# A change to a kernel

A Trainium2 kernel in Tile. Each change is traced through the code before it is run; then its result is given, and at the end why.

## The inputs

From the reference program:

~~~python
D_MODEL = 1024
BATCH = 1
SEQ = 2048
DEPTH = 1
D_MIX = D_MODEL
ATTN_WIDTH = D_MIX // 2
SSM_WIDTH = D_MIX - ATTN_WIDTH
QK_NOPE_DIM = 128
QK_ROPE_DIM = 64
V_HEAD_DIM = 128
N_ATTN_HEADS = ATTN_WIDTH // V_HEAD_DIM
Q_RANK = D_MODEL // 4
KV_RANK = D_MODEL // 8
ROPE_THETA = 10000.0
Q_BLOCK = 128
SSM_GROUP_CH = 16
SSM_GROUPS = SSM_WIDTH // SSM_GROUP_CH
SSM_STATE = 64
DT_MIN = 1e-3
DT_MAX = 1e-1
EPS = 1e-6
SPLITS = (Q_RANK, KV_RANK, QK_ROPE_DIM, ATTN_WIDTH, SSM_WIDTH, SSM_WIDTH)
D_IN = sum(SPLITS)
kernel_name = "hymba_mla_s5_sandwich_encoder"
_drawn_inputs = setup_inputs
def setup_inputs(seed: int = 0) -> dict:
    key = jax.random.key(seed)
    ks = jax.random.split(key, 24)
    f32 = jnp.float32
    L, G, P, H = DEPTH, SSM_GROUPS, SSM_STATE, SSM_GROUP_CH
    def nrm(k, shape, std):
        return jax.random.normal(k, shape, f32) * std
    def gain(k, n):
        return 1.0 + 0.05 * jax.random.normal(k, (L, n), f32)
    x = jax.random.normal(ks[0], (BATCH, SEQ, D_MODEL), f32)
    inc = jax.random.randint(ks[1], (BATCH, SEQ), 1, 3, dtype=jnp.int32)
    positions = jnp.cumsum(inc, axis=1, dtype=jnp.int32) - 1
    n_idx = jnp.arange(P, dtype=f32)
    lam_re = -0.5 + 0.01 * jax.random.normal(ks[2], (L, 2, G, P), f32)
    lam_im = math.pi * n_idx + 0.01 * jax.random.normal(ks[3], (L, 2, G, P), f32)
    log_dt = jax.random.uniform(ks[4], (L, 2, G), f32, math.log(DT_MIN), math.log(DT_MAX))
    return {
        "x": x,
        "positions": positions,
        "pre_norm_g": gain(ks[5], D_MODEL),
        "w_in": nrm(ks[6], (L, D_MODEL, D_IN), D_MODEL ** -0.5),
        "q_norm_g": gain(ks[7], Q_RANK),
        "w_uq": nrm(ks[8], (L, Q_RANK, N_ATTN_HEADS * (QK_NOPE_DIM + QK_ROPE_DIM)), Q_RANK ** -0.5),
        "kv_norm_g": gain(ks[9], KV_RANK),
        "w_ukv": nrm(ks[10], (L, KV_RANK, N_ATTN_HEADS * (QK_NOPE_DIM + V_HEAD_DIM)), KV_RANK ** -0.5),
        "attn_out_g": gain(ks[11], ATTN_WIDTH),
        "s5_lam_re": lam_re,
        "s5_lam_im": lam_im,
        "s5_log_dt": log_dt,
        "s5_b_re": nrm(ks[12], (L, 2, G, P, H), (2.0 * H) ** -0.5),
        "s5_b_im": nrm(ks[13], (L, 2, G, P, H), (2.0 * H) ** -0.5),
        "s5_c_re": nrm(ks[14], (L, 2, G, H, P), (2.0 * P) ** -0.5),
        "s5_c_im": nrm(ks[15], (L, 2, G, H, P), (2.0 * P) ** -0.5),
        "s5_d": nrm(ks[16], (L, SSM_WIDTH), 1.0),
        "w_glu": nrm(ks[17], (L, SSM_WIDTH, SSM_WIDTH), SSM_WIDTH ** -0.5),
        "b_glu": nrm(ks[18], (L, SSM_WIDTH), 0.02),
        "ssm_out_g": gain(ks[19], SSM_WIDTH),
        "w_out": nrm(ks[20], (L, D_MIX, D_MODEL), D_MIX ** -0.5),
        "post_norm_g": gain(ks[21], D_MODEL),
    }
def setup_inputs(seed=0):
    import zlib
    import numpy as np
    out = dict(_drawn_inputs(seed))
    spreads = {}
    factors = {'s5_lam_re': 200.0,
     'b_glu': 8.0,
     'ssm_out_g': 9.221,
     'q_norm_g': 4.24,
     'attn_out_g': 4.163,
     's5_log_dt': 22.216,
     's5_b_re': 29.328,
     's5_b_im': 29.008,
     's5_c_re': 29.104,
     's5_c_im': 29.056,
     's5_lam_im': 8.0}
    for name, (base, spread) in spreads.items():
        noise = np.random.default_rng([zlib.crc32(name.encode()), seed]).standard_normal(out[name].shape)
        drawn = base * np.exp(spread * noise) if base else spread * noise
        out[name] = __import__('jax').numpy.asarray(drawn.astype(out[name].dtype))
    for name, factor in factors.items():
        out[name] = (out[name] * factor).astype(out[name].dtype)
    return out
~~~

## The kernel

This version passes the check below. Parts that the changes do not touch are left out, as marked.

~~~python
import math
from contextlib import ExitStack
import numpy as np
import concourse.bass as bass
import concourse.tile as tile
from concourse import mybir
from concourse.masks import make_identity
from concourse._compat import with_exitstack
F32 = mybir.dt.float32
F32R = mybir.dt.float32r
BF16 = mybir.dt.bfloat16
I32 = mybir.dt.int32
AF = mybir.ActivationFunctionType
ALU = mybir.AluOpType
AX = mybir.AxisListType
PSUM = bass.MemoryType.PSUM
DRAM = bass.MemoryType.DRAM
P = 128
SEQ = 2048
DM = 1024
KD = DM // P
NT = SEQ // P
NH = 4
QR = 256
ROPE = 64
HALF = ROPE // 2
NZ = 448
NG = 32
GH = 16
T = 8
NC = SEQ // T
EPS = 1e-6
SCALE = (128 + 64) ** -0.5
MAGIC = 1.5 * 2.0 ** 23
TWO_PI = 2.0 * math.pi
# ... lines 36 to 41 left out
GELU_C = math.sqrt(2.0 / math.pi)
GELU_A = 0.044715
BUDGET = 1800
MANUAL = {mybir.EngineType.PE, mybir.EngineType.Activation, mybir.EngineType.DVE, mybir.EngineType.Pool, mybir.EngineType.SP}
def f32(a):
    return a.bitcast(F32)
class Metered:
    def __init__(self, eng):
        self.eng, self.n = eng, 0
    def __getattr__(self, name):
        f = getattr(self.eng, name)
        def call(out, *a, **k):
            self.n += 60 + math.prod(out.shape[1:])
            return f(out, *a, **k)
        return call
class Scratch:
    def __init__(self, pool, shape, tag):
        self.pool, self.shape, self.tag = pool, list(shape), tag
    def __call__(self):
        n = math.prod(self.shape[1:])
        t = self.pool.tile([P, 32 if n <= 32 else 512], F32, tag=self.tag, name=self.tag)[:, :n]
        return t.rearrange("p (a b) -> p a b", b=self.shape[2]) if len(self.shape) == 3 else t
def reduce_angle(eng, sc, out, ang):
    k = sc()
    eng.tensor_scalar(k, ang, 1.0 / TWO_PI, MAGIC, ALU.mult, ALU.add)
    eng.tensor_scalar(k, k, MAGIC, None, ALU.subtract)
    yield
    eng.scalar_tensor_tensor(out, k, -PI_1, ang, ALU.mult, ALU.add)
    for c in (PI_2, PI_3, PI_4):
        yield
        eng.scalar_tensor_tensor(out, k, -c, out, ALU.mult, ALU.add)
    yield
# ... lines 74 to 95 left out
def exp_of(eng, sc, pool, out, x):
# ... lines 97 to 108 left out
    e = pool.tile(sc.shape, I32, tag="expi", name="expi")
# ... lines 110 to 113 left out
def bc(ap, dims):
    return ap.to_broadcast(dims)
@with_exitstack
def tile_hymba(ctx, tc, x, pos, inv_freq, pre_g, w_in, q_g, w_uqT, w_uqr, kv_g, w_ukT, w_uv, attn_g,
# ... lines 118 to 121 left out
    V, A, G, PE, SP = nc.vector, nc.scalar, nc.gpsimd, nc.tensor, nc.sync
    xv = x.rearrange("(c s) d -> s c d", s=NT)
    ov = out.rearrange("(c s) d -> s c d", s=NT)
    dram = ctx.enter_context(tc.tile_pool(name="dram", bufs=1, space=DRAM))
    con = ctx.enter_context(tc.tile_pool(name="con", bufs=1))
    sm = ctx.enter_context(tc.tile_pool(name="sm", bufs=4))
    u_d = dram.tile([8, NG // 4, 2, 4 * GH, P], F32, tag="u_d", name="u_d")
    g_d = dram.tile([NT, P, 8, P], F32, tag="g_d", name="g_d")
    z_d = dram.tile([NT, P, NZ], F32, tag="z_d", name="z_d")
    o_d = dram.tile([NT, P, NH, P], F32, tag="o_d", name="o_d")
    y_d = dram.tile([8, NG // 4, 2, 4 * GH, P], F32, tag="y_d", name="y_d")
    k_d = dram.tile([NG, GH, 2 * T + 1, GH], F32, tag="k_d", name="k_d")
    ident = con.tile([P, P], F32, tag="ident", name="ident")
    make_identity(nc, ident)
    nhalf = con.tile([P, 4], F32, tag="nhalf", name="nhalf")
    G.memset(nhalf, -0.5)
    kvg = con.tile([P, 1], F32, tag="kvg", name="kvg")
    kvgs = con.tile([P, 1], F32, tag="kvgs", name="kvgs")
    qg = con.tile([P, 2], F32, tag="qg", name="qg")
    qgs = con.tile([P, 2], F32, tag="qgs", name="qgs")
    preg = con.tile([P, KD], F32, tag="preg", name="preg")
    def small_consts():
        SP.dma_start(kvg, kv_g)
        V.tensor_scalar(kvgs, kvg, SCALE, None, ALU.mult)
        SP.dma_start(qg, q_g)
        V.tensor_scalar(qgs, qg, SCALE, None, ALU.mult)
    def rsqrt_of(ss, n, scale, eps=EPS):
        v = sm.tile([P, n], F32, tag=f"rv{n}", name="rv")
        r = sm.tile([P, n], F32, tag=f"rr{n}", name="rr")
        V.tensor_scalar(v, ss, scale, eps, ALU.mult, ALU.add)
        G.tensor_tensor(r, v, nhalf[:, :n], ALU.pow)
        return r
    def split(hi, lo, src, scale=None):
        if scale is None:
            A.activation(hi, src, AF.Copy)
            V.tensor_tensor(lo, src, f32(hi), ALU.subtract)
        else:
            A.activation(hi, src, AF.Copy, scale=scale)
            V.scalar_tensor_tensor(lo, src, scale, f32(hi), ALU.mult, ALU.subtract)
    def mm3(ps, ahi, alo, bhi, blo, first, last):
        PE.matmul(ps, ahi, bhi, start=first, stop=False)
        PE.matmul(ps, ahi, blo, start=False, stop=False)
        PE.matmul(ps, alo, bhi, start=False, stop=last)
    midp = ctx.enter_context(tc.tile_pool(name="mid", bufs=1, side="right"))
    ropec = midp.tile([P, NT, HALF], F32, tag="ropec", name="ropec")
    ropes = midp.tile([P, NT, 2, HALF], F32, tag="ropes", name="ropes")
# ... lines 168 to 173 left out
    tab_d = dram.tile([P, NG // 4, 4 * n_tab], F32, tag="tab_d", name="tab_d")
    ph1, ph1a, ph1b, ph1g = (ExitStack() for _ in range(4))
    def pool(st, name, bufs, **kw):
        return st.enter_context(tc.tile_pool(name=name, bufs=bufs, reuse_waits="tile", **kw))
    wp = {"z": pool(ph1a, "wpa", 1)}
    wp["u"] = wp["z"]
    stg = pool(ph1, "stg", 8, side="right")
    jp = pool(ph1, "jp", 1, side="right")
    hp = pool(ph1, "hp", 1, side="right")
    hh = hp.tile([P, KD, 2, P], F32R, tag="hh", name="hh")
    hl = hp.tile([P, KD, 2, P], F32R, tag="hl", name="hl")
    wp["gs"] = pool(ph1, "wpc", 1, side="right")
    wp["ga"] = pool(ph1g, "wpb", 1, side="right")
    s5t = pool(ph1g, "s5t", 7, side="right")
    xp = pool(ph1b, "xp", 2, side="right")
    s5p = pool(ph1b, "s5p", 1, side="right")
    psT = pool(ph1, "psT", 2, space=PSUM)
    psZ = pool(ph1, "psZ", 5, space=PSUM)
    psK = pool(ph1, "psK", 1, space=PSUM)
    BLK = [("z", 0, NZ), ("u", 960, 512), ("ga", 448, 512), ("gs", 1472, 512)]
    wh, wl = {}, {}
    def load_raw(nm, c0, n, k):
        ring, tag = (stg, "st") if k % 4 == 3 else (s5t, "sc")
        raw = ring.tile([P, 512], F32, tag=tag, name=f"raw_{nm}{k}")
        SP.dma_start(raw[:, :n], w_in[k * P:(k + 1) * P, c0:c0 + n])
        return raw
    def split_w(nm, n, k, raw):
        if nm not in wh:
            wh[nm] = wp[nm].tile([P, KD, n], F32R, tag=f"wh_{nm}", name=f"wh_{nm}")
            wl[nm] = wp[nm].tile([P, KD, n], F32R, tag=f"wl_{nm}", name=f"wl_{nm}")
        split(wh[nm][:, k, :], wl[nm][:, k, :], raw[:, :n], preg[:, k:k + 1])
    def load_w(nm, c0, n, ks=range(KD)):
        for k in ks:
            split_w(nm, n, k, load_raw(nm, c0, n, k))
    def load_x(s):
        xt = xp.tile([P, DM], F32, tag="xt", name=f"xt{s}")
        SP.dma_start(xt, xv[s])
        return xt
    def norm_x(xt):
        junk = jp.tile([P, DM], BF16, tag="junk", name="junk")
        ss = sm.tile([P, 1], F32, tag="ss", name="ss")
        A.activation(junk, xt, AF.Square, accum_out=ss)
        r = rsqrt_of(ss, 1, 1.0 / DM)
        V.tensor_scalar(xt, xt, r, None, ALU.mult)
    def turn(xt, t):
        pts = []
        for j in range(2):
            pt = psT.tile([P, 4, P], F32, tag="pt", name="pt")
            for k in range(4):
                PE.transpose(pt[:, k, :], xt[:, (4 * j + k) * P:(4 * j + k + 1) * P], ident)
            pts.append(pt)
        for j in range(2):
            split(hh[:, 4 * j:4 * j + 4, t, :], hl[:, 4 * j:4 * j + 4, t, :], pts[j])
    def gemm(nm, n, t, between=None):
        ps = psZ.tile([P, 512], F32, tag="z", name=f"z_{nm}")
        for k in range(KD):
            if k == 5 and between:
                between()
            mm3(ps[:, :n], hh[:, k, t, :], hl[:, k, t, :], wh[nm][:, k, :], wl[nm][:, k, :], k == 0, k == KD - 1)
        return ps
    def do_z(s, between=None):
        ps = gemm("z", NZ, s % 2, between)
        z = stg.tile([P, 512], F32, tag="st", name="zst")
        A.activation(z[:, :NZ], ps[:, :NZ], AF.Copy)
        junk = jp.tile([P, DM], BF16, tag="junk", name="junk")
        ss = sm.tile([P, 2], F32, tag="ss2", name="ss2")
        A.activation(junk[:, :256], z[:, 0:256], AF.Square, accum_out=ss[:, 0:1])
        A.activation(junk[:, 256:384], z[:, 256:384], AF.Square, accum_out=ss[:, 1:2])
        v = sm.tile([P, 2], F32, tag="rv2", name="rv")
        r = sm.tile([P, 2], F32, tag="rr2", name="rr")
# ... lines 244 to 249 left out
    def gemm_t(nm, half):
        ps = psZ.tile([P, 2, 2, P], F32, tag="z", name=f"z_{nm}")
        for j in range(2):
            w = slice((2 * half + j) * P, (2 * half + j + 1) * P)
            for k in range(KD):
                mm3(ps[:, j].rearrange("p t c -> p (t c)"), wh[nm][:, k, w], wl[nm][:, k, w],
                    hh[:, k].rearrange("p t c -> p (t c)"), hl[:, k].rearrange("p t c -> p (t c)"), k == 0, k == KD - 1)
        return ps
    def do_u(s, half):
        ps = gemm_t("u", half)
        st = stg.tile([P, 2, 2, P], F32, tag="st", name="ust")
        A.activation(st, ps, AF.Copy)
        a, s8 = divmod(s, 8)
        for q in range(4):
            A.dma_start(u_d[s8:s8 + 2, 4 * half + q, a].rearrange("t p c -> p t c"),
                         st[(q % 2) * 64:(q % 2) * 64 + 64, q // 2])
    def do_gate(s, nm, half, k):
        ps = gemm_t(nm, half)
        t = stg.tile([P, 2, 2, P], F32, tag="tt", name="tt", bufs=2)
        A.activation(t, ps, AF.Tanh, scale=0.5)
        st = stg.tile([P, 2, 2, P], F32, tag="st", name="gst")
        V.scalar_tensor_tensor(st, t, 1.0, ps, ALU.add, ALU.mult)
        for j in range(2):
            SP.dma_start(g_d[s + j, :, k:k + 2, :], st[:, :, j, :])
    VM = Metered(V)
    def rope_tables():
        pi = s5p.tile([P, NT], I32, tag="pi", name="pi")
        pf = s5p.tile([P, NT], F32, tag="pf", name="pf")
        SP.dma_start(pi, pos)
        V.tensor_copy(pf, pi)
        inv = s5p.tile([P, HALF], F32, tag="inv", name="inv")
        SP.dma_start(inv, bc(inv_freq, [P, HALF]))
        sc = Scratch(s5t, [P, NT, HALF], "sc")
# ... lines 283 to 288 left out
    def s5_params():
        e = VM
        sc = Scratch(s5t, [P, NG], "scs")
        def new(tag, m=1):
            return s5p.tile([P, NG] + ([m] if m > 1 else []), F32, tag=tag, name=tag)
        def store(nm, ap):
            o, m = F[nm]
            G.dma_start(tab_d[:, :, o:o + 4 * m], ap.rearrange("p (q g) m -> p q (g m)", g=4))
        def neg(src, m):
            t_ = Scratch(s5t, [P, NG, m], "sc")()
            e.tensor_scalar(t_, src, -1.0, None, ALU.mult)
            return t_
# ... lines 301 to 346 left out
        tt = new("pwt", T // 2)
# ... lines 348 to 376 left out
        idx = {nm: s5p.tile([P, 16], F32, tag="idx" + nm, name="idx") for nm in "ab"}
# ... lines 378 to 450 left out
        pc = psK.tile([P, 4, P], F32, tag="k", name="pc")
# ... lines 452 to 458 left out
        dsk = s5p.tile([P, 4], F32, tag="dsk", name="dsk")
# ... lines 460 to 474 left out
    def tables():
        yield from rope_tables()
        yield from s5_params()
    gen = tables()
    def wait_steps(n):
        for _ in range(n):
            VM.n += BUDGET
            yield
    def step():
        VM.n -= BUDGET
        while VM.n < 0 and next(gen, "end") != "end":
            pass
    def blocks(s):
        pair = [(do_u, (s, 0)), (do_u, (s, 1)), (do_gate, (s, "ga", 0, 0)), (do_gate, (s, "ga", 1, 2)),
                (do_gate, (s, "gs", 0, 4)), (do_gate, (s, "gs", 1, 6))]
        x1 = xs[1]
        z0, z1 = [(do_z, (s, (lambda: turn(x1, 1)) if s <= 2 else None))], [(do_z, (s + 1,))]
        for f, a in z0 + z1 + pair if s in (0, NT - 2) else z0 + pair + z1:
            f(*a)
            yield
    def absorbed():
        uq = [s5t.tile([P, 512], F32, tag="sc", name=f"uqT{j}") for j in range(2)]
        ukT = s5t.tile([P, 512], F32, tag="sc", name="ukT")
        for j in range(2):
            SP.dma_start(uq[j], w_uqT[:, j * 512:(j + 1) * 512])
        SP.dma_start(ukT, w_ukT)
        yield
        pws = []
        for k in range(2):
            pw = psZ.tile([P, 512], F32, tag="z", name="pw")
            for h in range(NH):
                o = (h % 2) * 256 + k * P
                PE.matmul(pw[:, h * P:(h + 1) * P], uq[h // 2][:, o:o + P], ukT[:, h * P:(h + 1) * P], start=True, stop=True)
            pws.append(pw)
        yield
        raw = stg.tile([P, 2, 256], F32, tag="st", name="rawq")
        SP.dma_start(raw, w_uqr)
        yield
        for k in range(2):
            split(wab_h[:, k, :], wab_l[:, k, :], pws[k], qg[:, k:k + 1])
            split(wqr_h[:, k, :], wqr_l[:, k, :], raw[:, k, :], qgs[:, k:k + 1])
        yield
    warm = psK.tile([P, 4, P], F32, tag="k", name="warm")
    for n in range(24):
        PE.transpose(warm[:, n % 4, :], ident, ident)
    xt = xp.tile([P, DM], F32, tag="xt", name="xt0")
    halves = [slice(0, 512), slice(512, DM)]
    for c in halves:
        SP.dma_start(xt[:, c], xv[0][:, c])
    SP.dma_start(preg, pre_g)
    raws = [load_raw(*BLK[0], k) for k in range(4)]
    xs = [xt, load_x(1)]
    ss = sm.tile([P, 2], F32, tag="ss2", name="ss")
    junk = jp.tile([P, DM], BF16, tag="junk", name="junk")
    for j, c in enumerate(halves):
        A.activation(junk[:, c], xt[:, c], AF.Square, accum_out=ss[:, j:j + 1])
    v, r = (sm.tile([P, 1], F32, tag=f"r{x_}1", name=f"r{x_}") for x_ in "vr")
# ... lines 532 to 535 left out
    split_w("z", NZ, 0, raws[0])
    turn(xt, 0)
    for k in range(1, 4):
        split_w("z", NZ, k, raws[k])
    load_w(*BLK[0], range(4, 5))
    norm_x(xs[1])
    load_w(*BLK[0], range(5, KD))
    for s in range(0, NT, 2):
        last = s + 2 == NT
        blk = blocks(s)
        for n in range(4 if last else 8):
            next(blk)
            if s == 0 and n == 0:
                load_w(*BLK[1])
                small_consts()
            if not last and n == 0:
                xs = [load_x(s + 2), load_x(s + 3)]
            if s == 0 and n in (1, 2):
                load_w(*BLK[1 + n])
            if not last and n in ((4, 5) if s == 0 else (1, 2)):
                norm_x(xs[n - (4 if s == 0 else 1)])
            if n == 7 and s == 0:
                turn(xs[0], 0)
            elif n >= 6 and s > 0:
                turn(xs[n - 6], n - 6)
            if s > 0:
                step()
    assert next(gen, "end") == "end"
    ph1b.close()
    ph1a.close()
    ph2, ph2s, ph2q, s5x = (ExitStack() for _ in range(4))
    vp = pool(ph2, "vp", 1)
    kn_h = vp.tile([P, NT, P], F32R, tag="kn_h", name="kn_h")
    kn_l = vp.tile([P, NT, P], F32R, tag="kn_l", name="kn_l")
    wuv = vp.tile([P, 512], F32, tag="wuv", name="wuv")
# ... lines 571 to 574 left out
    kT_h = kp.tile([P, SEQ], F32R, tag="kT_h", name="kT_h")
    kT_l = kp.tile([P, SEQ], F32R, tag="kT_l", name="kT_l")
    krS = kp.tile([P, SEQ], F32R, tag="krS", name="krS")
    def keys(q):
        t4 = slice(4 * q, 4 * q + 4)
        c = slice(q * 512, q * 512 + 512)
        zk = stg.tile([P, 4, P], F32, tag="st", name="zk")
        zr = stg.tile([P, 4, 2, HALF], F32, tag="st", name="zr")
        SP.dma_start(zk, z_d[t4, :, 256:384].rearrange("s c d -> c s d"))
        SP.dma_start(zr.rearrange("p s a b -> p s (a b)"), z_d[t4, :, 384:448].rearrange("s c d -> c s d"))
        yield
        kr2 = stg.tile([P, 4, 2, ROPE], F32, tag="st", name="kr2")
        kab = stg.tile([P, 2, 4, 2, HALF], F32, tag="tt", name="kab", bufs=2)
        V.tensor_tensor(kab[:, 0], zr, bc(ropec[:, t4, :].unsqueeze(2), [P, 4, 2, HALF]), ALU.mult)
        G.tensor_tensor(kab[:, 1], zr[:, :, ::-1, :], ropes[:, t4], ALU.mult)
        d2 = [P, 4, 2, ROPE]
        G.tensor_tensor(kr2, bc(kab[:, 0].rearrange("p s a b -> p s (a b)").unsqueeze(2), d2),
                        bc(kab[:, 1].rearrange("p s a b -> p s (a b)").unsqueeze(2), d2), ALU.add)
        A.activation(kn_h[:, t4, :], zk, AF.Copy)
        yield
        pt = psT.tile([P, 512], F32, tag="pt", name="ptk")
        for i in range(4):
            PE.transpose(pt[:, i * P:(i + 1) * P], zk[:, i, :], ident)
        split(kT_h[:, c], kT_l[:, c], pt)
        V.tensor_tensor(kn_l[:, t4, :], zk, f32(kn_h[:, t4, :]), ALU.subtract)
        yield
        pr = psZ.tile([P, 512], F32, tag="z", name="ptr")
        for i in range(4):
            PE.transpose(pr[:, i * P:(i + 1) * P], kr2[:, i].rearrange("p a b -> p (a b)"), ident)
        A.activation(krS[:, c], pr, AF.Copy)
        V.tensor_tensor(krS[64:P, c], pr[64:P, :], f32(krS[64:P, c]), ALU.subtract)
        yield
    zqs = {}
    def load_zq(b):
        zqs[b] = qt_p.tile([P, 2, QR], F32, tag="zq", name="zq")
        SP.dma_start(zqs[b], z_d[2 * b:2 * b + 2, :, 0:QR].rearrange("s c d -> c s d"))
    def qprep(b, ps_pool, tg):
        qo = [None] * NH
# ... lines 613 to 616 left out
        pt = ps_pool.tile([P, 512], F32, tag=tg, name="ptq")
        for k in range(2):
            for t in range(2):
                PE.transpose(pt[:, k * 256 + t * P:k * 256 + (t + 1) * P], zq[:, t, k * P:(k + 1) * P], ident)
        if b + 1 < 8:
            load_zq(b + 1)
        zh = qt_p.tile([P, 2, 256], F32R, tag="zh", name="zh")
        zl = qt_p.tile([P, 2, 256], F32R, tag="zl", name="zl")
        zhf, zlf = (z.rearrange("p a b -> p (a b)") for z in (zh, zl))
        A.activation(zhf, pt, AF.Copy)
        yield
        V.tensor_tensor(zlf, pt, f32(zhf), ALU.subtract)
        yield
        qd = []
        def nope(h):
            qo[h] = qp.tile([P, 4, 256], F32R, tag="qo", name=f"qo{b}_{h}")
            ps = ps_pool.tile([P, 512], F32, tag=tg, name="psq")[:, 0:256]
            w = slice(h * P, (h + 1) * P)
            for k in range(2):
                mm3(ps, wab_h[:, k, w], wab_l[:, k, w], zh[:, k, :], zl[:, k, :], k == 0, k == 1)
            A.activation(qo[h][:, 0, :], ps, AF.Copy, scale=kvgs)
            yield
            V.scalar_tensor_tensor(qo[h][:, 1, :], ps, kvgs, f32(qo[h][:, 0, :]), ALU.mult, ALU.subtract)
            yield
        def rope(t):
            s = 2 * b + t
            ps = ps_pool.tile([P, 512], F32, tag=tg, name="psr")
# ... lines 644 to 649 left out
            ta = qt_p.tile(d, F32, tag="ta", name="ta")
            tb = qt_p.tile(d, F32, tag="tb", name="tb")
            V.tensor_tensor(ta, pv, bc(ropec[:, s, :].unsqueeze(1).unsqueeze(1), d), ALU.mult)
            V.tensor_tensor(tb, pv[:, :, ::-1, :], bc(ropes[:, s, :, :].unsqueeze(1), d), ALU.mult)
            q2 = qt_p.tile([P, NH, 2, ROPE], F32, tag="qd", name="qd", bufs=2)
# ... lines 655 to 659 left out
        def rope_turn(t):
            pt = ps_pool.tile([P, NH, P], F32, tag=tg, name="ptr2")
            for h in range(NH):
                PE.transpose(pt[:, h, :], qd[t][:, h].rearrange("p a b -> p (a b)"), ident)
            w = slice(t * P, (t + 1) * P)
            for h in range(NH):
                A.activation(qo[h][:, 2, w], pt[:, h, :], AF.Copy)
            yield
            for h in range(NH):
                V.tensor_tensor(qo[h][:, 3, w], pt[:, h, :], f32(qo[h][:, 2, w]), ALU.subtract)
            yield
        for p_ in (rope(0), rope(1), nope(0), nope(1), nope(2), nope(3), rope_turn(0), rope_turn(1)):
            yield from p_
        return qo
    def both(*gens):
        out, live = [None] * len(gens), list(range(len(gens)))
        while live:
            for i in list(live):
                try:
                    next(gens[i])
                except StopIteration as e:
                    out[i] = e.value
                    live.remove(i)
        return out
    def run(g, n):
        for _ in range(n):
            next(g)
    SP.dma_start(wuv, w_uv)
    ab = absorbed()
    ks = [keys(q) for q in range(4)]
    run(ab, 1)
    run(ks[0], 1)
    next(blk)
    run(ks[0], 1)
    run(ks[1], 1)
    next(blk)
    run(ab, 1)
    run(ks[0], 2)
    run(ks[1], 1)
    run(ks[2], 1)
    ph1g.close()
    qp = pool(ph2s, "qp", 6)
    qt_p = pool(ph2q, "qt", 1)
    wab_h = qt_p.tile([P, 2, 512], F32R, tag="wab_h", name="wab_h")
    wab_l = qt_p.tile([P, 2, 512], F32R, tag="wab_l", name="wab_l")
    wqr_h = qt_p.tile([P, 2, 256], F32R, tag="wqr_h", name="wqr_h")
    wqr_l = qt_p.tile([P, 2, 256], F32R, tag="wqr_l", name="wqr_l")
    run(ab, 1)
    q0 = qprep(0, psZ, "z")
    next(q0)
    run(ks[2], 1)
    next(blk)
    run(ks[1], 2)
    run(ks[3], 1)
    V.tensor_scalar(wuv, wuv, kvg, None, ALU.mult)
    run(ab, 1)
    run(q0, 1)
    run(ks[2], 1)
    run(ks[3], 1)
    run(q0, 1)
    next(blk)
    run(ks[2], 1)
    run(q0, 1)
    run(q0, 1)
    run(ks[3], 1)
    run(q0, 1)
    run(q0, 1)
    run(ks[3], 1)
    run(q0, 1)
    run(q0, 1)
    qo0 = []
    def q0run():
        qo0.append((yield from q0))
    both(q0run())
    ph1.close()
# ... lines 735 to 742 left out
    Gt = [s1.tile([P, 2 * NC + 2], F32, tag=f"G{i}", name=f"G{i}") for i in range(2)]
    Xm = [s1.tile([P, 2, NC], F32, tag=f"X{i}", name=f"X{i}") for i in range(2)]
    Bm = [s1.tile([P, 4, 2, 32], F32, tag=f"Bm{i}", name=f"Bm{i}") for i in range(2)]
# ... lines 746 to 748 left out
    def s5_load(q):
        tb = s1.tile([P, 4 * n_tab], F32, tag="tab", name=f"tab{q}", bufs=2)
        SP.dma_start(tb, tab_d[:, q, :])
        def fld(nm, n=1):
            o, m = F[nm]
            ap = tb[:, o:o + 4 * m * n]
            return ap.rearrange("p (r g m) -> p g r m", r=n, g=4) if n > 1 else ap.rearrange("p (g m) -> p g m", g=4)
        f = dict(qr=fld("qr"), qi=fld("qi"), bt=fld("bt0", 3), bb=fld("br", 2), ct=fld("ct0", 3), aa=fld("aa0", 4),
                 bc=fld("bc"), bs=fld("bs"), rt=fld("rt"), v=[])
        S5[q] = f
    def u_load(q):
        f = S5[q]
        f["u"] = s1.tile([P, 2, 4, P], F32, tag="u4", name=f"u4_{q}")
        for s8 in range(8):
            SP.dma_start(f["u"][s8 * GH:(s8 + 1) * GH].rearrange("h a g c -> h (a g) c"),
                         u_d[s8, q].rearrange("a (g h) c -> h (a g) c", g=4))
    U = [s1.tile([P, 2, 4, P], F32R, tag=f"u{x_}", name=f"u{x_}") for x_ in "hl"]
    M = [s1.tile([P, 4, P], F32R, tag=f"m{x_}", name=f"m{x_}") for x_ in "hl"]
    def u_split(q, half):
        w = slice(2 * half, 2 * half + 2)
        h, l_, r = (t_[:, :, w, :] for t_ in (*U, S5[q]["u"]))
        A.activation(h, r, AF.Copy)
        yield
        G.tensor_tensor(l_, r, f32(h), ALU.subtract)
    def m_split(q):
        m3 = S5[q].pop("m3")
        A.activation(M[0], m3, AF.Copy)
        yield
        G.tensor_tensor(M[1], m3, f32(M[0]), ALU.subtract)
    def ops4(tile_, q_r, q_i, c1, c2):
        d = [P, 2, T, GH]
        def q4(q):
            return bc(q.unsqueeze(1).unsqueeze(3), d)
        def c4(c):
            return bc(c.unsqueeze(2), d)
        return tile_.rearrange("p a (s h) -> p a s h", h=GH), q4(q_r), c4(c1), q4(q_i), c4(c2)
    def two(eng, tile_, tmp, *o):
        t4, q1, c1, q2, c2 = ops4(tile_, *o)
        eng.tensor_tensor(t4, q1, c1, ALU.mult)
        eng.tensor_tensor(ops4(tmp, *o)[0], q2, c2, ALU.mult)
    def v_build(q, i):
        f = S5[q]
        vt = s2.tile([P, 2, P], F32, tag="v", name="v", bufs=6)
        tmp = s2.tile([P, 2, P], F32, tag="tmp", name="tmp", bufs=2)
        two(G if q else V, vt, tmp, f["qr"][:, i, :], f["qi"][:, i, :], f["ct"][:, i, 0:2, :], f["ct"][:, i, 1:3, :])
        f["v"].append(vt)
        yield
        (G if q else V).tensor_tensor(vt, vt, tmp, ALU.add)
    def b_build(q):
        for p_, c in ((slice(0, 64), slice(0, GH)), (slice(64, P), slice(GH, 32))):
            G.tensor_copy(Bm[q % 2][p_, :, :, c], S5[q]["bb"][p_])
        yield
    def k_build(q):
        f = S5[q]
        bm = Bm[q % 2]
        pk = psM.tile([P, 512], F32, tag="m", name="pk")
# ... lines 805 to 808 left out
        ks = s2.tile([P, P], F32, tag="ks", name="ks")
# ... lines 810 to 815 left out
        m3 = s1.tile([P, 4, P], F32, tag="m3", name="m3")
# ... lines 817 to 820 left out
    def in_time(t):
        return t.rearrange("p r (c a) -> p r a c", a=2)
    def of_tiles(t):
        return t.rearrange("p r (a c) -> p r a c", a=2)
    def group(g):
# ... lines 826 to 828 left out
        wt = s2.tile([P, 2, P], F32, tag="w", name="w")
        tmp = s2.tile([P, 2, P], F32, tag="tmp", name="tmp", bufs=2)
# ... lines 831 to 836 left out
        t3 = s2.tile([P, 3, 16, 16], F32, tag="t3", name="t3", bufs=2)
        t3b = s2.tile([P, 2, 16, 16], F32, tag="t3b", name="t3b")
        d = [P, 2, 16, 16]
        def b4(t):
            return bc(t[:, i, :].unsqueeze(1).unsqueeze(1), d)
# ... lines 842 to 848 left out
        pw = psM.tile([P, 512], F32, tag="m", name="pw2")
        for ri in range(2):
            PE.transpose(pw[:, ri * P:(ri + 1) * P], wt[:, ri, :], ident)
        wh_, wl_ = (s2.tile([P, 256], F32R, tag=x_, name=x_) for x_ in ("wTh", "wTl"))
# ... lines 853 to 858 left out
        px = psM.tile([P, 2, NC], F32, tag="m", name="px")
# ... lines 860 to 865 left out
        ta = s2.tile(d, F32, tag="ta", name="ta")
        tb = s2.tile(d, F32, tag="tb", name="tb")
# ... lines 868 to 884 left out
        hc = s2.tile(d, F32, tag="hc", name="hc")
        tb2 = s2.tile(d, F32, tag="tb2", name="tb2")
# ... lines 887 to 895 left out
        py = psY.tile([P, 2, P], F32, tag="y", name="py")
# ... lines 897 to 901 left out
        for ri in range(2):
            PE.matmul(py, f["v"][i][:, ri, :], hc[:, ri, :], start=False, stop=ri == 1)
        if i == 0:
            f["y"] = s1.tile([P, 2, 4, P], F32, tag="y4", name=f"y4_{q}")
        A.activation(f["y"][:, :, i, :], py, AF.Copy)
        if i == 3:
            for s8 in range(8):
# ... lines 909 to 912 left out
    START = [S5_0]
    for g_ in range(NG):
        START.append(START[-1] + (6 if g_ in (20, 21) else 7))
    PLACE = {t_: (g_, t_ - START[g_]) for g_ in range(NG) for t_ in range(START[g_], START[g_ + 1])}
    V_AT = [2, 4, 5, 7]
    live, extra = [], []
    def s5_pre(t):
        if t == -1:
            s5_load(0)
            u_load(0)
            extra.append(u_split(0, 0))
        if t in V_AT:
            extra.append(v_build(0, V_AT.index(t)))
        if t == 1:
            extra.append(b_build(0))
        if t == V_AT[3] + 2:
            extra.append(k_build(0))
        g, o = PLACE.get(t, (-1, 0))
        if g >= 0:
            q, i = divmod(g, 4)
            if o == 0:
                live.append(group(g))
                if i == 0 and q < 7:
                    s5_load(q + 1)
            if i == 1 and o == 3:
                extra.append(u_split(q, 1))
            if i == 1 and o == (4 if q == 0 else 0):
                extra.append(m_split(q))
            if q > 0 and i == 0 and o == 1:
                extra.append(k_build(q))
            if q < 7:
                if i == 1 and o == 5:
                    u_load(q + 1)
                if o == 5:
                    extra.append(v_build(q + 1, i))
                if i == 2 and o == 4:
                    extra.append(b_build(q + 1))
                if i == 3 and o == 4:
                    extra.append(u_split(q + 1, 0))
        for x_ in list(extra):
            if next(x_, "end") == "end":
                extra.remove(x_)
        for x_ in live:
            next(x_)
    def s5_post(t):
        for x_ in list(live):
            if next(x_) == "end":
                live.remove(x_)
    def scores(qo, st, i):
        qt, kb = i % 2, i // 2
        w = slice(qt * P, (qt + 1) * P)
        c = slice(kb * 512, (kb + 1) * 512)
        ps = psS.tile([P, 512], F32, tag="s", name="sc")
        PE.matmul(ps, qo[:, 0, w], kT_h[:, c], start=True, stop=False)
        PE.matmul(ps, qo[:, 0, w], kT_l[:, c], start=False, stop=False)
        PE.matmul(ps, qo[:, 1, w], kT_h[:, c], start=False, stop=False)
        PE.matmul(ps, qo[:, 2, w], krS[:, c], start=False, stop=False)
        PE.matmul(ps, qo[:, 3, w], krS[:, c], start=False, stop=True)
        V.tensor_reduce(st["nm"][:, qt, kb:kb + 1], ps, AX.X, ALU.max, negate=True)
        st["s"] = ps
    def expo(st, i):
        qt, kb = i % 2, i // 2
        e = ep.tile([P, 512], F32, tag="e", name="e")
        A.activation(e, st.pop("s"), AF.Exp, bias=st["nm"][:, qt, kb:kb + 1], accum_out=st["L"][:, qt, kb:kb + 1])
        st["e"][qt, kb] = e
    def stats(st):
        nm, L = st["nm"], st["L"]
        d = [P, 2, 4]
        m = sm.tile([P, 2], F32, tag="m", name="m")
        V.tensor_reduce(m, nm, AX.X, ALU.min)
        f = sm.tile(d, F32, tag="f", name="f")
# ... lines 984 to 988 left out
        t = sm.tile([P, 2], F32, tag="lt", name="lt")
# ... lines 990 to 993 left out
    def norm(st, i, eng):
        qt, kb = i % 2, i // 2
        e, f = st["e"][qt, kb], st["f"][:, qt, kb:kb + 1]
        if eng == "V":
            V.tensor_scalar(e, e, f, None, ALU.mult)
        elif eng == "G":
            G.tensor_tensor(e, e, bc(f, [P, 512]), ALU.mult)
        else:
            A.activation(e, e, AF.Copy, scale=f)
    def transp(st, j, tail=None):
        pt = (psX if tail and j % 3 == 2 else psP).tile([P, 2, 2, P], F32, tag="p", name="pt2")
# ... lines 1005 to 1009 left out
        if tail is None:
            hi = pp.tile([P, 512], F32R, tag="phi", name="phi")
            lo = pp.tile([P, 512], F32R, tag="plo", name="plo")
        else:
            hi = pp.tile([P, 512], F32R, tag="phi" if j % 2 else "plo", name="phi")
            lo = ep.tile([P, 512], F32R, tag="e", name="plo")
# ... lines 1016 to 1019 left out
    def av(st, j):
        if j == 0:
            st["av"] = psA.tile([P, 256], F32, tag="av", name="av")
        hi, lo = st["p"].pop(j)
        for kk in range(2):
            kt = 2 * j + kk
            w = slice(kk * 256, (kk + 1) * 256)
            o = st["av"]
            PE.matmul(o, kn_h[:, kt, :], hi[:, w], start=kt == 0, stop=False)
            PE.matmul(o, kn_l[:, kt, :], hi[:, w], start=False, stop=False)
            PE.matmul(o, kn_h[:, kt, :], lo[:, w], start=False, stop=kt == NT - 1)
        if j == 7:
            st["avs"] = op.tile([P, 256], F32, tag="avs", name="avs", bufs=1)
            A.activation(st["avs"], st["av"], AF.Copy)
    def unit_out(b, h, st):
        ps = psQ.tile([P, 512], F32, tag="q", name="po")[:, 0:256]
        PE.matmul(ps, wuv[:, h * P:(h + 1) * P], st["avs"], start=True, stop=True)
        o = op.tile([P, 2, P], F32, tag="o", name="o")
        A.activation(o.rearrange("p t c -> p (t c)"), ps, AF.Copy)
        SP.dma_start(o_d[2 * b:2 * b + 2, :, h, :].rearrange("t p c -> p t c"), o)
    wo_h, wo_l, W3 = {}, {}, {}
    ph3w = ExitStack()
    def out_weights():
        wp3 = pool(ctx, "wp3", 1, side="right")
        rawp = pool(ph3w, "rawp", 2, side="right")
        raws = []
        def load_w3(n):
            raws.append(rawp.tile([P, DM], F32, tag="raw", name="raw"))
            if n < 2:
                SP.dma_start(raws[n].rearrange("p (k c) -> p k c", k=2),
                             w_glu[2 * n * P:2 * (n + 1) * P, :].rearrange("(k p) c -> p k c", p=P))
            elif n < KD + 2:
                SP.dma_start(raws[n], w_out[(n - 2) * P:(n - 1) * P, :])
        load_w3(0)
        load_w3(1)
        ga = wp3.tile([P, KD], F32, tag="ga", name="ga")
        SP.dma_start(ga[:, 0:4], attn_g)
        SP.dma_start(ga[:, 4:8], ssm_g)
        halfc = wp3.tile([P, 1], F32, tag="halfc", name="halfc")
        G.memset(halfc, 0.5)
        hb = wp3.tile([P, 4], F32, tag="hb", name="hb")
        SP.dma_start(hb, b_glu)
        ones = wp3.tile([P, 1], F32, tag="ones", name="ones")
        G.memset(ones, 1.0)
        wg_h = wp3.tile([P, 4, 512], F32R, tag="wg_h", name="wg_h")
        wg_l = wp3.tile([P, 4, 512], F32R, tag="wg_l", name="wg_l")
        W3.update(hb=hb, ones=ones, wg_h=wg_h, wg_l=wg_l)
        for k in range(KD):
            wo_h[k] = wp3.tile([P, DM], F32R, tag=f"woh{k}", name=f"woh{k}")
            wo_l[k] = wp3.tile([P, DM], F32R, tag=f"wol{k}", name=f"wol{k}")
# ... lines 1070 to 1088 left out
    def mixer():
# ... lines 1090 to 1095 left out
        def half(ap, h):
            return ap[:, 2 * h:2 * h + 2].rearrange("p a t c -> p (a t c)")
        def load_y(m):
            a, s8 = divmod(2 * m, 8)
            y = yp.tile([P, 4, 2, P], F32, tag="y", name="y")
            for t in range(2):
                for q in range(2):
                    SP.dma_start(y[64 * q:64 * q + 64, :, t, :], y_d[s8 + t, q::2, a].rearrange("q r c -> r q c"))
            return dict(m=m, y=y, pg=[], acc=[], res={})
        def load_og(d):
            pl, m = og[d["m"] % 2], d["m"]
            d["o"] = pl.tile([P, 4, 2, P], F32, tag="o", name="o")
            d["g"] = pl.tile([P, 8, 2, P], F32, tag="g", name="g")
            for t in range(2):
                SP.dma_start(d["o"][:, :, t, :], o_d[2 * m + t])
                SP.dma_start(d["g"][:, :, t, :], g_d[2 * m + t])
        def gelu(d):
            ys = [half(d["y"], h) for h in range(2)]
            ts = [tp.tile([P, 512], F32, tag="t", name="t") for h in range(2)]
            def cubic(h):
                A.activation(ts[h], ys[h], AF.Square)
                V.scalar_tensor_tensor(ts[h], ts[h], 1.0 / GELU_A, ys[h], ALU.add, ALU.mult)
            def gate(h):
                V.scalar_tensor_tensor(ys[h], ts[h], 1.0, ys[h], ALU.add, ALU.mult)
# ... lines 1120 to 1127 left out
            for nm in ("yh", "yl"):
                d[nm] = tp.tile([P, 4, 2, P], F32R, tag=nm, name=nm, bufs=2 if nm == "yh" else 1)
# ... lines 1130 to 1138 left out
        def glu(d, ob):
            j = ob % 2
            if j == 0:
                d["pg"].append(ps3.tile([P, 2, 2 * P], F32, tag="pg", name="pg"))
            w = slice(ob * P, (ob + 1) * P)
            for k in range(4):
                mm3(d["pg"][-1][:, j, :], wg_h[:, k, w], wg_l[:, k, w], d["yh"][:, k].rearrange("p t c -> p (t c)"),
                    d["yl"][:, k].rearrange("p t c -> p (t c)"), k == 0, k == 3)
        def part(d, src, h, c):
            if "ah" not in d:
                for nm in ("ah", "al"):
                    d[nm] = lp["a", d["m"] % 2].tile([P, 8, 2, P], F32R, tag=nm, name=nm)
            return *(half(d[nm][:, c:c + 4], h) for nm in ("ah", "al")), half(src, h)
        def hi(p_):
            A.activation(p_[0], p_[2], AF.Copy)
        def lo(p_):
            V.tensor_tensor(p_[1], p_[2], f32(p_[0]), ALU.subtract)
        def squares(d, src, h, scale):
            q = tp.tile([P, 2, 2 * P], F32, tag="sq", name="sq")
            A.activation(q.rearrange("p a c -> p (a c)"), half(src, h), AF.Square, scale=scale)
            return q
        def summed(d, sq):
            acc = tp.tile([P, 2 * P], F32, tag="acc", name="acc")
            G.tensor_tensor(sq[0], sq[0], sq[1], ALU.add)
            G.tensor_tensor(acc, sq[0][:, 0, :], sq[0][:, 1, :], ALU.add)
            d["acc"].append(acc)
# ... lines 1165 to 1180 left out
        def ssm(d):
            ys, gs = ([half(d["y"], h) for h in range(2)], [half(d["g"], 2 + h) for h in range(2)])
            vs = [tp.tile([P, 2, 2 * P], F32, tag="v", name="v") for h in range(2)]
            def tanh(h):
                for j in range(2):
                    A.activation(vs[h][:, j, :], d["pg"][h][:, j, :], AF.Tanh, scale=0.5,
                                 bias=hb[:, 2 * h + j:2 * h + j + 1])
            def gate(h):
                V.scalar_tensor_tensor(ys[h], vs[h].rearrange("p a c -> p (a c)"), 1.0, ys[h], ALU.add, ALU.mult)
                V.tensor_tensor(gs[h], ys[h], gs[h], ALU.mult)
# ... lines 1191 to 1207 left out
        def factors(d):
            ss = ps3.tile([P, 4], F32, tag="ss", name="ss", bufs=1)
            for t in range(2):
                for br in range(2):
                    o = 2 * t + br
                    PE.matmul(ss[:, o:o + 1], d["acc"][br][:, t * P:(t + 1) * P], ones, start=True, stop=True)
            d["r"] = rsqrt_of(ss, 4, 1.0 / 512)
        PARTS, LAST = [(0, 512), (512, DM)], [(0, 512), (512, 768), (768, DM)]
        def wout_mm(d, t, cs):
            c = slice(*cs)
            d["po"] = []
            for br in range(2):
                po = lp["ps"].tile([P, 512], F32, tag="o", name="po")[:, 0:c.stop - c.start]
                for k in range(4 * br, 4 * br + 4):
                    mm3(po, d["ah"][:, k, t, :], d["al"][:, k, t, :], wo_h[k][:, c], wo_l[k][:, c], k % 4 == 0, k % 4 == 3)
                d["po"].append(po)
        def comb(d, t, cs):
            if cs[0] == 0:
                d["res"][t] = (lp["res"].tile([P, DM], F32, tag="res", name="res"),
                               sm.tile([P, 4], F32, tag="ss2", name="ss2"), [])
            res, s2_, sums = d["res"][t]
            c, w = slice(*cs), slice(0, cs[1] - cs[0])
            u = lp["u"].tile([P, 512], F32, tag="u", name="u")[:, w]
# ... lines 1231 to 1233 left out
            jk = lp["u"].tile([P, 512], BF16, tag="jk", name="jk", bufs=1)[:, w]
# ... lines 1235 to 1240 left out
        def post(d, t):
            res, _, sums = d["res"].pop(t)
            s = 2 * d["m"] + t
            r = sm.tile([P, 1], F32, tag="rr1", name="rr")
# ... lines 1245 to 1254 left out
        def load_x3(d, t):
            d["x", t] = lp["xr"].tile([P, DM], F32, tag="xr", name="xr")
            SP.dma_start(d["x", t], xv[2 * d["m"] + t])
        def stage(g):
            if g is not None:
                next(g, None)
        NP = NT // 2
# ... lines 1262 to 1283 left out
        for _ in range(2):
# ... lines 1285 to 1289 left out
        for nm, bufs in (("u", 2), ("res", 2), ("xr", 3)):
            lp[nm] = pool(ctx, nm, bufs)
        postg = pool(ctx, "pg", 1).tile([P, DM], F32, tag="postg", name="postg")
# ... lines 1293 to 1345 left out
        for _ in d["post"]:
            pass
    units = [(b, h) for b in range(8) for h in range(NH)]
    NU = len(units)
    qo = {0: qo0[0]}
    sts = {}
    late, qb = None, None
    NLAG, LAG, AVLAG = 9, 11, 2
    QOFF = {0, 1, 2, 4, 5, 6}
    s5_pre(-1)
    p3 = None
    TAIL = [[(0, "V"), (1, "A"), (2, "G"), (3, "G")], [(k, "G") for k in range(4, 8)]]
    for t in range(8 * NU + LAG + AVLAG + 2):
        n, i = divmod(t, 8)
        if n >= 1 and i == 0 and n - 1 < NU:
            run(sts[n - 1]["stats"], 1)
        if t < 8 * NU and t >= NLAG:
            norm(sts[(t - NLAG) // 8], (t - NLAG) % 8, "A" if late is None else "V")
        s5_pre(t)
        if n < NU:
            b, h = units[n]
            if i == 0:
                sts[n] = dict(e={}, p={}, nm=sm.tile([P, 2, 4], F32, tag="nm", name="nm"),
                              L=sm.tile([P, 2, 4], F32, tag="L", name="L"))
            scores(qo[b][h], sts[n], i)
        m, j = divmod(t - LAG, 8)
        lo = transp(sts[m], j, p3) if 0 <= m < NU else None
        if n < NU:
            expo(sts[n], i)
            if t == 8 * NU - 1:
                V.tensor_tensor(lo[0], lo[1], f32(lo[2]), ALU.subtract)
                lo = None
            if i == 7:
                sts[n]["stats"] = stats(sts[n])
                run(sts[n]["stats"], 1)
        if lo is not None:
            V.tensor_tensor(lo[0], lo[1], f32(lo[2]), ALU.subtract)
        if t == 8 * NU - 1:
            norm(sts[NU - 2], 7, "V")
        elif 0 <= t - 8 * NU < len(TAIL):
            for k, eng in TAIL[t - 8 * NU]:
                norm(sts[NU - 1], k, eng)
        m, j = divmod(t - LAG - AVLAG, 8)
        if 0 <= m < NU:
            av(sts[m], j)
        m, j = divmod(t - LAG - AVLAG - 1, 8)
        if 0 <= m < NU and j == 7:
            unit_out(*units[m], sts.pop(m))
        s5_post(t)
        if n < NU and b + 1 < 8:
            k = 8 * h + i
            if k == 0:
                qb, qn = qprep(b + 1, psQ, "q"), 0
            held = qn % 2 == 1
            if qb and (held if i == 4 else i != 5 and PLACE.get(t, (0, 0))[1] in QOFF):
                qn += 1
                try:
                    next(qb)
                except StopIteration as e_:
                    qo[b + 1] = e_.value
                    qb = None
        if n < NU and h == NH - 1 and i == 7:
            assert b == 7 or b + 1 in qo
            qo.pop(b)
        if late is None and t >= START[NG] + 8 and b == 7:
            s5x.close()
            ph2q.close()
# ... lines 1413 to 1425 left out
_OUTS = [((SEQ, DM), "float32")]
# ... lines 1427 to 1458 left out
def build(nc, arrays):
    args = [nc.dram_tensor(f"in_{k}_dram", a.shape, mybir.dt.from_np(a.dtype), kind="ExternalInput").ap()
            for k, a in arrays.items()]
    outs = [nc.dram_tensor(f"out_{i}_dram", shape, mybir.dt.from_np(np.dtype(dtype)), kind="ExternalOutput").ap()
            for i, (shape, dtype) in enumerate(_OUTS)]
    with tile.TileContext(nc) as tc:
        tile_hymba(tc, *args, *outs)
def kernel(**inputs):
    import concourse.bacc as _bacc
    from concourse.bass_utils import run_bass_kernel_spmd as _run
    arrays = layout({k: np.asarray(v) for k, v in inputs.items()})
    nc = _bacc.Bacc("TRN2", target_bir_lowering=False, num_devices=1)
    build(nc, arrays)
    r = _run(nc, [{f"in_{k}_dram": a for k, a in arrays.items()}], core_ids=[0])
    return r.results[0]["out_0_dram"].reshape(1, SEQ, DM)
~~~

## The check

Each version is built for the chip and then run in the instruction-level simulator with its race detector on. The run must end, and the outputs must be finite and agree with the reference within bounds. A version can fail by a data race, a semaphore race, a deadlock, NaN or inf, wrong values, a read of memory that it has not written, or a refusal by the build. The simulator fills memory that was never written with NaN and refuses most reads of bytes that still belong to an earlier tile. Tile gives a tile its slot at its first write; tiles of one tag take their slots in the order in which the code first writes them, while other ready work may be reordered; a deadlock over slots is found when the kernel is built. The race detector takes semaphore waits and drains, with what follows from them, as order. Queue order serves between TensorE's matmuls and transposes, except in the row-tile case below; on another engine it does not order a compute instruction's write after an earlier compute instruction's read, whatever the distance. It also counts as data races, when nothing orders them, two engines on one PSUM bank and 32-partition quadrant, reads included; two matmuls from different row tiles of one tiling mode into one bank and quadrant; and two Pool instructions in which different Q7 cores both read or both write the same 16 partitions, the cores being counted from each operand's start partition. A wait on an engine's compute instruction covers its earlier compute instructions. Most reads of SBUF or PSUM bytes last written under another tensor's name are refused, padding included.

## Change 1, to the kernel above

~~~diff
--- before.py
+++ after.py
@@ -514,9 +514,38 @@
             split(wab_h[:, k, :], wab_l[:, k, :], pws[k], qg[:, k:k + 1])
             split(wqr_h[:, k, :], wqr_l[:, k, :], raw[:, k, :], qgs[:, k:k + 1])
         yield
-    warm = psK.tile([P, 4, P], F32, tag="k", name="warm")
-    for n in range(24):
-        PE.transpose(warm[:, n % 4, :], ident, ident)
+    def keys(q):
+        t4 = slice(4 * q, 4 * q + 4)
+        c = slice(q * 512, q * 512 + 512)
+        zk = stg.tile([P, 4, P], F32, tag="st", name="zk")
+        zr = stg.tile([P, 4, 2, HALF], F32, tag="st", name="zr")
+        SP.dma_start(zk, z_d[t4, :, 256:384].rearrange("s c d -> c s d"))
+        SP.dma_start(zr.rearrange("p s a b -> p s (a b)"), z_d[t4, :, 384:448].rearrange("s c d -> c s d"))
+        yield
+        kr2 = stg.tile([P, 4, 2, ROPE], F32, tag="st", name="kr2")
+        kab = stg.tile([P, 2, 4, 2, HALF], F32, tag="tt", name="kab", bufs=2)
+        V.tensor_tensor(kab[:, 0], zr, bc(ropec[:, t4, :].unsqueeze(2), [P, 4, 2, HALF]), ALU.mult)
+        G.tensor_tensor(kab[:, 1], zr[:, :, ::-1, :], ropes[:, t4], ALU.mult)
+        d2 = [P, 4, 2, ROPE]
+        G.tensor_tensor(kr2, bc(kab[:, 0].rearrange("p s a b -> p s (a b)").unsqueeze(2), d2),
+                        bc(kab[:, 1].rearrange("p s a b -> p s (a b)").unsqueeze(2), d2), ALU.add)
+        A.activation(kn_h[:, t4, :], zk, AF.Copy)
+        yield
+        pt = psT.tile([P, 512], F32, tag="pt", name="ptk")
+        for i in range(4):
+            PE.transpose(pt[:, i * P:(i + 1) * P], zk[:, i, :], ident)
+        split(kT_h[:, c], kT_l[:, c], pt)
+        V.tensor_tensor(kn_l[:, t4, :], zk, f32(kn_h[:, t4, :]), ALU.subtract)
+        yield
+        pr = psZ.tile([P, 512], F32, tag="z", name="ptr")
+        for i in range(4):
+            PE.transpose(pr[:, i * P:(i + 1) * P], kr2[:, i].rearrange("p a b -> p (a b)"), ident)
+        A.activation(krS[:, c], pr, AF.Copy)
+        V.tensor_tensor(krS[64:P, c], pr[64:P, :], f32(krS[64:P, c]), ALU.subtract)
+        yield
+    def run(g, n):
+        for _ in range(n):
+            next(g)
     xt = xp.tile([P, DM], F32, tag="xt", name="xt0")
     halves = [slice(0, 512), slice(512, DM)]
     for c in halves:
@@ -533,9 +562,10 @@
     G.tensor_tensor(r, v, nhalf[:, :1], ALU.pow)
     for c in halves:
         V.tensor_scalar(xt[:, c], xt[:, c], r, math.sqrt(DM), ALU.mult, ALU.mult)
-    split_w("z", NZ, 0, raws[0])
+    for k in range(2):
+        split_w("z", NZ, k, raws[k])
     turn(xt, 0)
-    for k in range(1, 4):
+    for k in range(2, 4):
         split_w("z", NZ, k, raws[k])
     load_w(*BLK[0], range(4, 5))
     norm_x(xs[1])
@@ -545,6 +575,10 @@
         blk = blocks(s)
         for n in range(4 if last else 8):
             next(blk)
+            if last and n == 1:
+                ab = absorbed()
+                ks = [keys(q) for q in range(4)]
+                run(ks[0], 1)
             if s == 0 and n == 0:
                 load_w(*BLK[1])
                 small_consts()
@@ -575,35 +609,6 @@
     kT_h = kp.tile([P, SEQ], F32R, tag="kT_h", name="kT_h")
     kT_l = kp.tile([P, SEQ], F32R, tag="kT_l", name="kT_l")
     krS = kp.tile([P, SEQ], F32R, tag="krS", name="krS")
-    def keys(q):
-        t4 = slice(4 * q, 4 * q + 4)
-        c = slice(q * 512, q * 512 + 512)
-        zk = stg.tile([P, 4, P], F32, tag="st", name="zk")
-        zr = stg.tile([P, 4, 2, HALF], F32, tag="st", name="zr")
-        SP.dma_start(zk, z_d[t4, :, 256:384].rearrange("s c d -> c s d"))
-        SP.dma_start(zr.rearrange("p s a b -> p s (a b)"), z_d[t4, :, 384:448].rearrange("s c d -> c s d"))
-        yield
-        kr2 = stg.tile([P, 4, 2, ROPE], F32, tag="st", name="kr2")
-        kab = stg.tile([P, 2, 4, 2, HALF], F32, tag="tt", name="kab", bufs=2)
-        V.tensor_tensor(kab[:, 0], zr, bc(ropec[:, t4, :].unsqueeze(2), [P, 4, 2, HALF]), ALU.mult)
-        G.tensor_tensor(kab[:, 1], zr[:, :, ::-1, :], ropes[:, t4], ALU.mult)
-        d2 = [P, 4, 2, ROPE]
-        G.tensor_tensor(kr2, bc(kab[:, 0].rearrange("p s a b -> p s (a b)").unsqueeze(2), d2),
-                        bc(kab[:, 1].rearrange("p s a b -> p s (a b)").unsqueeze(2), d2), ALU.add)
-        A.activation(kn_h[:, t4, :], zk, AF.Copy)
-        yield
-        pt = psT.tile([P, 512], F32, tag="pt", name="ptk")
-        for i in range(4):
-            PE.transpose(pt[:, i * P:(i + 1) * P], zk[:, i, :], ident)
-        split(kT_h[:, c], kT_l[:, c], pt)
-        V.tensor_tensor(kn_l[:, t4, :], zk, f32(kn_h[:, t4, :]), ALU.subtract)
-        yield
-        pr = psZ.tile([P, 512], F32, tag="z", name="ptr")
-        for i in range(4):
-            PE.transpose(pr[:, i * P:(i + 1) * P], kr2[:, i].rearrange("p a b -> p (a b)"), ident)
-        A.activation(krS[:, c], pr, AF.Copy)
-        V.tensor_tensor(krS[64:P, c], pr[64:P, :], f32(krS[64:P, c]), ALU.subtract)
-        yield
     zqs = {}
     def load_zq(b):
         zqs[b] = qt_p.tile([P, 2, QR], F32, tag="zq", name="zq")
@@ -681,22 +686,19 @@
                     out[i] = e.value
                     live.remove(i)
         return out
-    def run(g, n):
-        for _ in range(n):
-            next(g)
     SP.dma_start(wuv, w_uv)
-    ab = absorbed()
-    ks = [keys(q) for q in range(4)]
     run(ab, 1)
-    run(ks[0], 1)
-    next(blk)
     run(ks[0], 1)
     run(ks[1], 1)
     next(blk)
-    run(ab, 1)
     run(ks[0], 2)
     run(ks[1], 1)
     run(ks[2], 1)
+    next(blk)
+    run(ab, 1)
+    run(ks[1], 2)
+    run(ks[2], 1)
+    run(ks[3], 1)
     ph1g.close()
     qp = pool(ph2s, "qp", 6)
     qt_p = pool(ph2q, "qt", 1)
@@ -707,26 +709,19 @@
     run(ab, 1)
     q0 = qprep(0, psZ, "z")
     next(q0)
-    run(ks[2], 1)
     next(blk)
-    run(ks[1], 2)
-    run(ks[3], 1)
+    run(ks[2], 2)
     V.tensor_scalar(wuv, wuv, kvg, None, ALU.mult)
     run(ab, 1)
     run(q0, 1)
-    run(ks[2], 1)
     run(ks[3], 1)
     run(q0, 1)
     next(blk)
-    run(ks[2], 1)
-    run(q0, 1)
     run(q0, 1)
     run(ks[3], 1)
-    run(q0, 1)
-    run(q0, 1)
+    run(q0, 2)
     run(ks[3], 1)
-    run(q0, 1)
-    run(q0, 1)
+    run(q0, 3)
     qo0 = []
     def q0run():
         qo0.append((yield from q0))
@@ -914,7 +909,7 @@
     for g_ in range(NG):
         START.append(START[-1] + (6 if g_ in (20, 21) else 7))
     PLACE = {t_: (g_, t_ - START[g_]) for g_ in range(NG) for t_ in range(START[g_], START[g_ + 1])}
-    V_AT = [2, 4, 5, 7]
+    V_AT = [0, 1, 3, 4]
     live, extra = [], []
     def s5_pre(t):
         if t == -1:
@@ -1361,6 +1356,9 @@
             run(sts[n - 1]["stats"], 1)
         if t < 8 * NU and t >= NLAG:
             norm(sts[(t - NLAG) // 8], (t - NLAG) % 8, "A" if late is None else "V")
+        m, j = divmod(t - LAG - AVLAG, 8)
+        if 0 <= m < NU and j == 7:
+            av(sts[m], j)
         s5_pre(t)
         if n < NU:
             b, h = units[n]
@@ -1386,7 +1384,7 @@
             for k, eng in TAIL[t - 8 * NU]:
                 norm(sts[NU - 1], k, eng)
         m, j = divmod(t - LAG - AVLAG, 8)
-        if 0 <= m < NU:
+        if 0 <= m < NU and j < 7:
             av(sts[m], j)
         m, j = divmod(t - LAG - AVLAG - 1, 8)
         if 0 <= m < NU and j == 7:
~~~

### Trace

1. Hunks in order.
 - The `warm` tile (psK, tag "k") and its 24 transposes go; `keys` and `run` are defined earlier, text unchanged.
 - `split_w("z", NZ, 1, ...)` moves before `turn(xt, 0)`.
 - At s=14, n=1 the loop creates `ab` and `ks` and runs the first stage of `ks[0]` (stg, tag "st", from z_d).
 - The old `keys`, `run`, `ab` and `ks` go from their later places.
 - The sequence of `run(ab)`, `run(ks)`, `next(blk)` and `run(q0)` is reordered around `ph1g.close()`.
 - `V_AT` becomes [0, 1, 3, 4].
 - `av` for j == 7 moves ahead of `s5_pre` and `scores`; the other j stay.

2. Does anything need `warm`? The name has no other printed use. The other psK user is `pc = psK.tile(..., name="pc")`, a separate tile, so bytes of `warm` could not serve it. `ident` is still made by `make_identity` and still read by `turn`. This closes.

3. The split of k=1: `wh["z"]` is created at k=0, raws[1] is among the four loads already issued, and preg is loaded before them. `turn` writes hh and hl, other tiles. Slots of wh and raws are unchanged in order. No fault here.

4. Are names unbound when `keys` starts early? Its first stage uses stg, SP, z_d, P, F32 and HALF only. `kn_h`, `kT_h`, `kT_l` and `krS` appear from stage 2 on, and stage 2 of `ks[0]` runs after `krS = kp.tile(...)`. Closures look up at run time. z_d[0:4] was written by `do_z` for s = 0 to 3, twelve tiles earlier (its store is in left-out lines). `absorbed` is only created in the loop; its body starts at `run(ab, 1)` afterwards.

5. Stage counts. A `keys` generator has four yields.
 - ks[0]: loop 1, then 1, then 2: four.
 - ks[1]: 1, 1, 2: four.
 - ks[2]: 1, 1, 2: four.
 - ks[3]: 1 before the close, then 1, 1, 1: four.
 - ab: 1, 1, 1, 1, its four yields.
 - q0: 1 + 1 + 1 + 1 + 2 + 3 = 9; the old text also gives 1 + 8 = 9.
 All key columns are therefore written before any `scores`.

6. Blocks of s=14: order z0 + z1 + pair, eight items. The loop takes z, z, u, u; `ph1a.close()` then frees z and u weights safely. Afterwards there are four `next(blk)`: ga0, ga1 before `ph1g.close()`, gs0, gs1 after. wp["ga"] lives in ph1g, wp["gs"] in ph1, so each weight is alive. The s5t tiles of `absorbed` are read by its second stage, which also precedes the close. wab_h and the rest are created before stage 4 writes them; q0's second and third steps follow stage 4, so its rope products come after the wqr split.

7. Could tag "st" (8 slots) block? First writes in order: zk0, zr0, ust, ust, kr2_0, zk1, zr1, gst(ga0), kr2_1, zk2, zr2, gst(ga1), kr2_2, zk3, zr3, rawq, gst(gs0), kr2_3, gst(gs1). The largest standing set is zk2, kr2_2, zk3, zr3, rawq plus a gst: six. Even on a strict rotation, kr2_1 takes zk0's slot, freed by ks[0] stage 3, already issued; kr2_2 takes kr2_0's; zk3 takes zk1's; gs0's gst takes kr2_1's; kr2_3 takes zk2's. Each release precedes in the code. Tag "tt" alternates kab and tt, each consumed in its own stage, so two slots hold.

8. Tag "z" in psZ (5 banks): ga0, ptr0, ga1, pw, pw, ptr1, gs0, ptr2, ptq. Both pw remain until ab's fourth stage, which the code writes after ptr2. Is that a cycle? Live at ptr2 are pw, pw and ptr2, with gs0 freed by its gate: four at worst. Under strict rotation ptr2 would take ga1's bank, released by its gate, and ptq the first pw's bank, released by the splits of stage 4; these read pws, raw, qg and qgs and write wab and wqr, none depending on ptq. The code writes them before ptq's first write. Neither reading gives a cycle.

9. `V_AT`. `s5_load(0)` and `u_load(0)` are at t = -1, so S5[0] exists at t = 0 and Tile orders the table DMA before its readers. Each `v_build` has two steps: (0,1), (1,2), (3,4), (4,5). At t=1 and t=4 the older one finishes before the newer starts, since `extra` is walked in order, so the "tmp" slots suffice for them; "v" holds four of six. `b_build(0)` remains at t=1. `k_build(0)` is at V_AT[3] + 2 = 6, after the last add at 5, the same spacing as 7, 8, 9 before. f["v"] is appended in index order. `m_split(0)` keeps its tick and finds m3 earlier than before.

10. Does an earlier `k_build` clash with group 0 in psM? S5_0, psM's buffer count and parts of `k_build` and `group` are left out. What prints shows pk and pw2 as tiles of one tag that Tile orders and waits for; for q > 0 `k_build` already starts at o == 1 inside a group. Nothing printed makes pk's release wait on a later tile of that tag.

11. `av` with j = 7 falls at t = 8m + 20. The transposes of j=7 are at 8m + 18, where `lo` is also subtracted in the same tick, so st["p"][7] and its bytes are two ticks old (the line storing st["p"] is left out). j = 6 ran at 8m + 19, so accumulation order and `stop=kt == NT - 1` are preserved. `unit_out` is at 8m + 21 and reads avs. m = 31: t = 268, below 271. The new m, j are reassigned before `transp`. The guard j < 7 prevents a second pop. Accumulation into psA is interrupted only by matmuls to other tiles, and the Trainium skill's PSUM page says the first-matmul flag clears its own bank, so scores elsewhere cannot clear it.

12. Weighing: no fault is found that holds on every schedule. The riskiest new access is the early load of zk0 and zr0, held across the pool closes; it sits in stg of ph1, closed only after `both(q0run())`, and the slot count of step 7 closes it. The remaining doubt is the psM interleaving with unseen lines. The forecast is a pass.

Verdict before the run: it passes the check (chance of passing: 88 in 100).

### Result

The version passed the check. It also gave the right result on a Trainium2 chip.

## Why change 1 passed

A near version deadlocked:

~~~text
DeadlockException: Deadlock detected!
Tile sc_3953 (needed by I-4007, InstTensorTensor from kernel.py::55) is waiting for a slot of tag 'sc' (without tag= or offset=, a tile's tag is its name) of pool 's5t' (bufs=7); all of that tag's slots are held by sc_3593, sc_3594, sc_3952, sc_3954, ukT_3999, uqT0_3997, uqT1_3998.
If the tiles on a line above must be live at the same time, raise bufs= for their tag or give some of them another tag.
  line 1469, in kernel: build(nc, arrays)
  line 1462, in build: with tile.TileContext(nc) as tc:
~~~

From that version to this one:

~~~diff
--- before.py
+++ after.py
@@ -579,5 +579,4 @@
                 ab = absorbed()
                 ks = [keys(q) for q in range(4)]
-                run(ab, 1)
                 run(ks[0], 1)
             if s == 0 and n == 0:
@@ -689,4 +688,5 @@
         return out
     SP.dma_start(wuv, w_uv)
+    run(ab, 1)
     run(ks[0], 1)
     run(ks[1], 1)
~~~

Change 1 starts the first stage of `ks[0]`, and only creates the `absorbed` generator, inside the last loop pass, while `step()` still drives `gen`. `Scratch` tiles for the tables and the three tiles of `absorbed` share tag "sc" of `s5t`, which has 7 slots. `ab = absorbed()` only makes a generator; its body first runs at `run(ab, 1)` after `SP.dma_start(wuv, w_uv)`, past `assert next(gen, "end") == "end"`. No table tile is then still to be first written.

The near version ran `run(ab, 1)` in the loop. Its message lists seven holders: sc_3593, sc_3594, sc_3952, sc_3954, ukT_3999, uqT0_3997 and uqT1_3998. The waiter, sc_3953, has a lower number than the three weight tiles but is first needed by I-4007. That fits the settled rule that a tile gets its slot at its first write. The weight tiles are released only by the matmuls of the second stage of `absorbed`, which the code writes after the loop. Why those matmuls could not run ahead is not printed.

`run(ks[0], 1)` may stay in the loop because it takes "st" tiles from `stg`. The simulator passed and the chip gave the right result.

The trace in hindsight. The forecast was right. Step 4 holds the deciding fact, "its body starts at `run(ab, 1)` afterwards", but uses it only for unbound names. Steps 7 and 8 count tags "st" and "z"; the seven slots of "sc" against `gen` are not counted, and step 12 names zk0 and zr0 as the riskiest access. The decisive protection was thus seen but not recognised.

Recounted: four stages for each `keys` and for `ab`, nine steps of q0 before `both(q0run())`, six standing "st" tiles, four standing "z" tiles in five banks, and `av` at 268, below 271.

Step 10 and part of step 11 rested on left-out lines. The pass settles the psM doubt for this version.

To carry over. When work is hoisted into a loop that still drives another generator, count the slots of every tag the two share, and check whether the hoisted tiles' releasing reads are written only after the loop.
